# A change to a kernel

A Trainium2 kernel in raw Bass. Each change is traced through the code before it is run; then its result is given, and at the end why.

## The inputs

From the reference program:

~~~python
D_MODEL = 1024
BATCH = 1
SEQ = 512
DEPTH = 1
GRID_W = 64
CTX_LEN = 256
N_HEADS = 8
QK_NOPE_DIM = 64
QK_ROPE_DIM = 32
V_HEAD_DIM = 64
Q_LORA_RANK = 384
KV_LORA_RANK = 256
ROPE_THETA = 10000.0
CONV_DIM = 512
CONV_WIDTH = 3
D_FF = 2816
Q_BLOCK = 128
EPS = 1e-6
ATTN_DIM = N_HEADS * V_HEAD_DIM
KV_END = KV_LORA_RANK
KR_END = KV_END + QK_ROPE_DIM
Q_END = KR_END + Q_LORA_RANK
CX_END = Q_END + CONV_DIM
CB_END = CX_END + CONV_DIM
CC_END = CB_END + CONV_DIM
GA_END = CC_END + D_MODEL
GC_END = GA_END + D_MODEL
IN_COLS = GC_END
kernel_name = 'hybrid_mla_shortconv_convffn_dit_block'
_drawn_inputs = setup_inputs
def setup_inputs(seed: int = 0) -> dict:
    key = jax.random.key(seed)
    ks = jax.random.split(key, 24)
    L, D = DEPTH, D_MODEL
    def nrm(k, shape, fan_in, gain=1.0):
        return jax.random.normal(k, shape, jnp.float32) * (gain * fan_in ** -0.5)
    def norm_gain(k, shape):
        return 1.0 + 0.05 * jax.random.normal(k, shape, jnp.float32)
    def bias(k, shape):
        return 0.02 * jax.random.normal(k, shape, jnp.float32)
    return {
        'x': jax.random.normal(ks[0], (BATCH, SEQ, D), jnp.float32),
        'c': jax.random.normal(ks[1], (BATCH, D), jnp.float32),
        'ctx': jax.random.normal(ks[2], (BATCH, CTX_LEN, D), jnp.float32),
        'c_ctx': jax.random.normal(ks[3], (D,), jnp.float32),
        'w_ada': nrm(ks[4], (L, D, 6 * D), D, 0.5),
        'b_ada': bias(ks[5], (L, 6 * D)),
        'norm1_g': norm_gain(ks[6], (L, D)),
        'w_in': nrm(ks[7], (L, D, IN_COLS), D),
        'q_norm_g': norm_gain(ks[8], (L, Q_LORA_RANK)),
        'kv_norm_g': norm_gain(ks[9], (L, KV_LORA_RANK)),
        'w_uq': nrm(ks[10], (L, Q_LORA_RANK, N_HEADS * (QK_NOPE_DIM + QK_ROPE_DIM)), Q_LORA_RANK),
        'w_ukv': nrm(ks[11], (L, KV_LORA_RANK, N_HEADS * (QK_NOPE_DIM + V_HEAD_DIM)), KV_LORA_RANK),
        'conv_w': nrm(ks[12], (L, CONV_WIDTH, CONV_DIM), CONV_WIDTH),
        'conv_b': bias(ks[13], (L, CONV_DIM)),
        'w_attn_out': nrm(ks[14], (L, ATTN_DIM, D), ATTN_DIM),
        'w_conv_out': nrm(ks[15], (L, CONV_DIM, D), CONV_DIM),
        'w_o': nrm(ks[16], (L, D, D), D),
        'norm2_g': norm_gain(ks[17], (L, D)),
        'w_up': nrm(ks[18], (L, D, 2 * D_FF), D),
        'ffn_conv_w': nrm(ks[19], (L, CONV_WIDTH, 2 * D_FF), CONV_WIDTH),
        'ffn_conv_b': bias(ks[20], (L, 2 * D_FF)),
        'w_down': nrm(ks[21], (L, D_FF, D), D_FF),
        'final_g': norm_gain(ks[22], (D,)),
    }
def setup_inputs(seed=0):
    import zlib
    import numpy as np
    out = dict(_drawn_inputs(seed))
    spreads = {}
    factors = {'ctx': 8.0,
     'c_ctx': 4.159,
     'norm1_g': 3.045,
     'q_norm_g': 8.0,
     'kv_norm_g': 8.0,
     'w_uq': 4.16,
     'conv_b': 26.147,
     'norm2_g': 3.579,
     'ffn_conv_b': 8.0}
    for name, (base, spread) in spreads.items():
        noise = np.random.default_rng([zlib.crc32(name.encode()), seed]).standard_normal(out[name].shape)
        drawn = base * np.exp(spread * noise) if base else spread * noise
        out[name] = __import__('jax').numpy.asarray(drawn.astype(out[name].dtype))
    for name, factor in factors.items():
        out[name] = (out[name] * factor).astype(out[name].dtype)
    return out
~~~

## The kernel

This version passes the check below. Parts that the changes do not touch are left out, as marked.

~~~python
from contextlib import ExitStack
import numpy as np
import concourse.bass as bass
from concourse import mybir
F32 = mybir.dt.float32
F32R = mybir.dt.float32r
ACT = mybir.ActivationFunctionType
ALU = mybir.AluOpType
AX = mybir.AxisListType
P = 128
D = 1024
T = 512
C = 256
K = T + C
GRID_W = 64
HEADS = 8
NOPE, ROPE, VDIM = 64, 32, 64
QK = NOPE + ROPE
# ... lines 19 to 30 left out
DT = D // P
# ... lines 32 to 34 left out
HALVES = ((0, T // 2), (T // 2, T))
SLOTS = 4
RAW = 2
UNIT = 1024
# ... lines 39 to 48 left out
U_ADA = 0
U_KR = U_ADA + 2 * DT - 4
U_UQ = (U_KR + 2, U_KR + 3, U_KR + 5, U_KR + 6)
# ... lines 52 to 61 left out
CHUNK = 2 * P
# ... lines 63 to 66 left out
    (j, n, at, size) for j in range(1, CT) for n, size in ((0, 8), (1, 8), (2, 6)) for at in range(0, 3 * DT, size))
# ... lines 68 to 73 left out
def build(nc, x, c, ctx, c_ctx, w_ada, b_ada, norm1_g, w_in, q_norm_g, kv_norm_g, w_uq, w_ukv, conv_w,
# ... lines 75 to 77 left out
    with stack:
        def sem(name):
            return stack.enter_context(nc.semaphore(name))
        def sb(name, shape, dt=F32, scope=stack):
            return scope.enter_context(nc.sbuf_tensor(name, shape, dt))
        raw = sb("raw", [P, RAW, UNIT])
        whi = sb("whi", [P, SLOTS, UNIT], F32R)
        wlo = sb("wlo", [P, SLOTS, UNIT], F32R)
        hhi = sb("hhi", [P, DT, T], F32R)
        hlo = sb("hlo", [P, DT, T], F32R)
        work = sb("work", [P, 6, T])
        tab = sb("tab", [P, T])
# ... lines 90 to 105 left out
        chi = sb("chi", [P, DT, C], F32R, scope=early)
        clo = sb("clo", [P, DT, C], F32R, scope=early)
# ... lines 108 to 121 left out
        krot = sb("krot", [P, K], scope=cq)
        krot2 = sb("krot2", [P, T], scope=cq)
        qtmp = sb("qtmp", [P, T], scope=cq)
# ... lines 125 to 167 left out
        ps = stack.enter_context(nc.psum_tensor("ps", [P, 8, BANK], F32))
# ... lines 169 to 184 left out
        w_hi, w_lo, w_used = sem("w_hi"), sem("w_lo"), sem("w_used")
        S = {}
        def s(name):
            if name not in S:
                S[name] = sem(name)
            return S[name]
        def wait(e, semaphore, value):
            if not (isinstance(value, int) and value <= 0):
                e.wait_ge(semaphore, value)
# ... lines 194 to 199 left out
        def rows_of(w, k0, k1, c0, n):
            cols = w[:, c0:c0 + n] if isinstance(c0, int) else w[:, bass.ds(c0, n)]
            return cols.rearrange("(k p) n -> p k n", p=P)[:, k0:k1, :]
        def load(sp, u, slot, pieces):
            if isinstance(u, int) and u < U_KR + RAW:
                sp.wait_ge(s("win_lo"), DT - RAW + u - U_KR + 1)
            else:
                sp.wait_ge(w_lo, u - RAW + 1)
            if not isinstance(u, int):
# ... lines 209 to 211 left out
        def column_tile(slot, w, c0, kt=DT):
            view = raw[:, slot % RAW, 0:kt * P].rearrange("p (k n) -> p k n", n=P)
            h = kt // 2
            return [(view[:, 0:h, :], rows_of(w, 0, h, c0, P)), (view[:, h:kt, :], rows_of(w, h, kt, c0, P))]
# ... lines 216 to 219 left out
        def row_tile(slot, w, k):
            r = w[k * P:(k + 1) * P, :] if isinstance(k, int) else w[bass.ds(k * P, P), :]
            return [(raw[:, slot % RAW, 0:512], r[:, 0:512]), (raw[:, slot % RAW, 512:1024], r[:, 512:1024])]
        def arrived(e, u, slot):
            r = slot % RAW
            if isinstance(u, int) and u < U_KR:
                e.wait_ge(ada_loaded[slot], 32 * (u // SLOTS + 2))
            else:
                e.wait_ge(raw_loaded[r], 32 * ((u - r - U_KR) // RAW + 1) if isinstance(u, int) else (u - r - U_KR) * 16 + 32)
        def plain(t, slot, n=UNIT):
            return [t[:, slot, 0:n]]
        def headed_raw(slot, g):
            v = raw[:, slot % RAW, 0:g * QK].rearrange("p (g n) -> p g n", n=QK)
            r = v[:, :, NOPE:QK].rearrange("p g (a h j) -> p g a h j", a=2, h=2)
            return [v, r[:, :, :, 1, :], r[:, :, :, 0, :]]
        def headed(t, slot, g):
            v = t[:, slot, 0:g * P].rearrange("p (g n) -> p g n", n=P)
# ... lines 237 to 244 stand in the diff
                return plain(adaraw, slot), plain(whi, slot), plain(wlo, slot)
            if isinstance(u, int) and u == U_N:
                return plain(raw, slot % RAW), [nhi[:]], [nlo[:]]
# ... lines 248 to 253 stand in the diff
            rv, hv, _ = views(u, slot)
            for n, (r, h) in enumerate(zip(rv, hv)):
                ins = nc.scalar.activation(h, r, ACT.Copy)
            ins.then_inc(w_hi, 1)
        def split_lo(e, u, slot, engine=None):
            e.wait_ge(w_hi, u + 1)
            rv, hv, lv = views(u, slot)
            for r, h, l in zip(rv, hv, lv):
                ins = (engine or nc.gpsimd).tensor_tensor(out=l, in0=r, in1=h.bitcast(F32), op=ALU.subtract)
            ins.then_inc(w_lo, 1)
        def used(e, u):
            e.wait_ge(w_used, u + 1)
        def query_ready(e, h):
            if h % 2 == 0:
                e.wait_ge(s("q_ps"), h // 2 + 1)
            else:
                used(e, U_UQ[h // 2])
        flat = work[:].rearrange("p a n -> p (a n)")
        sqk = [flat[:, m * K:(m + 1) * K] for m in range(2)]
        def qval(h):
            return (qtmp[:], work[:, 3, :])[h % 2]
        def probs(g):
            if g % 3 < 2:
                return prob[:, g % 3, :]
            return flat[:, 2 * T:2 * T + K]
        kraw = flat[:, 2 * T + K:2 * T + 2 * K]
# ... lines 280 to 288 left out
        conv_y = tab[:]
# ... lines 290 to 299 left out
        def tile_of(t, slot, k, n=P):
            return t[:, slot, k * n:(k + 1) * n]
        def mm3(pe, o, l, r, start, stop):
            pe.matmul(o, l[0], r[0], start=start, stop=False)
            pe.matmul(o, l[0], r[1], start=False, stop=False)
            return pe.matmul(o, l[1], r[0], start=False, stop=stop)
        def project(pe, o, slot, hi, lo, kt=DT, k0=0, start=True, stop=True):
            for k in range(kt):
                last = mm3(pe, o, (tile_of(whi, slot, k0 + k), tile_of(wlo, slot, k0 + k)),
                           (hi[:, k, :], lo[:, k, :]), start and k == 0, stop and k == kt - 1)
            return last
# ... lines 311 to 320 left out
        def _(sp):
# ... lines 322 to 342 left out
            def ada_load(u):
                if u < 0:
                    at = 0
                else:
                    at = (u // 4 + 1) * CHUNK
# ... lines 348 to 382 left out
            sp.dma_start(tab[64:P, :], rope_tab).then_inc(s("tab_loaded"), 16)
            for n in range(2):
                u = U_KR + n
                kr = raw[:, u % RAW, 0:DT // 2 * QK].rearrange("p (k n) -> p k n", n=QK)
# ... lines 387 to 407 left out
            def load_ada2(n):
                k, g = n // 4, n % 4
                wait(sp, s("ada2_used"), n - 2)
# ... lines 411 to 422 left out
            for n, at in enumerate((2 * D, 5 * D)):
                sp.dma_start(gbc[:, n, :], b_ada[at:at + D].partition_broadcast(P)).then_inc(s("gbc_loaded"), 16)
# ... lines 425 to 454 left out
        def _(pool):
# ... lines 456 to 461 left out
            nc.gpsimd.memset(hhi[:, 0, :].bitcast(F32), 0.0).then_inc(s("idle_zero"), 1)
            nc.gpsimd.memset(chl[:].bitcast(F32), 0.0).then_inc(s("chl_zero"), 1)
            def latent_lo(k):
                pool.wait_ge(s("win_hi"), k + 1)
                for hi, lo, r in latent_parts(k):
                    ins = nc.gpsimd.tensor_tensor(out=lo, in0=r, in1=hi.bitcast(F32), op=ALU.subtract)
                ins.then_inc(s("win_lo"), 1)
# ... lines 469 to 475 stand in the diff
                nc.gpsimd.tensor_tensor(out=qlo[0:QK, h, :], in0=qval(h)[0:QK, :], in1=qhi[0:QK, h, :].bitcast(F32),
                                        op=ALU.subtract).then_inc(s("q_lo"), 1)
                if h in (1, 3, 4, 5):
                    u = {1: U_UQ[3], 3: U_CC0, 4: U_V, 5: U_N}[h]
                    split_lo(pool, u, u % SLOTS)
            pool.wait_ge(s("q_lo"), HEADS)
            def keys_split(h):
                pool.wait_ge(s("k_raw"), h // 2 * 2 + 2)
                wait(pool, s("s_ps"), TT * (h - 1))
                src = kraw[h % 2 * NOPE:(h % 2 + 1) * NOPE, :]
                if h > 0:
                    nc.gpsimd.tensor_scalar(khi[0:NOPE, h % 2, :], src, 1.0, None, ALU.mult).then_inc(s("k_hi"), 1)
                if h % 2 == 0:
                    pool.wait_ge(s("k_hi"), h + 1)
                    nc.gpsimd.tensor_tensor(out=klo[0:NOPE, 0, :], in0=src, in1=khi[0:NOPE, 0, :].bitcast(F32),
                                            op=ALU.subtract).then_inc(s("k_lo_even"), 1)
            def output_lo(h):
                r = slice((h % 2) * VDIM, (h % 2 + 1) * VDIM)
                pool.wait_ge(s("o_hi"), h + 1)
                nc.gpsimd.tensor_tensor(out=qlo[r, h // 2 * 2, :], in0=work[r, 0, :], in1=qhi[r, h // 2 * 2, :].bitcast(F32),
                                        op=ALU.subtract).then_inc(s("o_lo"), 1)
            split_lo(pool, U_CONV, U_CONV % SLOTS)
            pool.wait_ge(w_lo, U_CONV + 1)
# ... lines 499 to 502 left out
            def conv_split(g0, g1):
                for g in range(g0, g1):
                    if g in SPLIT_AT:
                        split_lo(pool, U_CONV + SPLIT_AT[g], (U_CONV + SPLIT_AT[g]) % SLOTS)
                        pool.wait_ge(w_lo, U_CONV + SPLIT_AT[g] + 1)
            def conv_lo(j):
                pool.wait_ge(s("z_hi"), j + 1)
                nc.gpsimd.tensor_tensor(out=qlo[:, 2 * j + 1, :], in0=conv_y, in1=qhi[:, 2 * j + 1, :].bitcast(F32),
                                        op=ALU.subtract).then_inc(s("z_lo"), 1)
                pool.wait_ge(s("z_lo"), j + 1)
            split_lo(pool, U_CONV + 1, (U_CONV + 1) % SLOTS)
            pool.wait_ge(w_lo, U_CONV + 2)
# ... lines 515 to 546 left out
            for t in range(TT - 1):
                pool.wait_ge(s("y_scaled"), t + 1)
                nc.gpsimd.tensor_tensor(out=yo[:, t, :], in0=yo[:, t, :], in1=fgbc[:], op=ALU.mult).then_inc(s("y_gain"), 1)
            pool.wait_ge(s("x3_sum"), 2 * TT - 1)
            nc.gpsimd.tensor_tensor(out=yo[:, TT - 1, 0:512], in0=x2[:, TT - 1, 0:512], in1=fgbc[:, 0:512],
                                    op=ALU.mult).then_inc(s("y_part0"), 1)
        @block.scalar
        def _(act):
# ... lines 555 to 561 left out
            nc.scalar.activation(chl[:, :, 0:2], cvec[:], ACT.Copy).then_inc(s("chl_hi"), 1)
            nc.scalar.activation(small[:, 31:32], eps[:, 0:1], ACT.Sqrt).then_inc(s("table"), 1)
            def upper_copy(t):
                act.wait_ge(s("xT_ps"), t + 1)
                nc.scalar.activation(xnT[:, 4:8, t * P:(t + 1) * P], ps[:, UPPER_BANK[t], :]
                                     .rearrange("p (k n) -> p k n", n=P), ACT.Copy).then_inc(s("xT_act"), 1)
            def token_rms(t):
                act.wait_ge(s(f"x_loaded{t}"), 16)
                wait(act, s("x_ssq"), t)
# ... lines 571 to 577 left out
            def mod_rows1(c_):
                used(act, 4 * c_ - 1)
                wait(act, s("cols1_ps"), c_ - 1)
                nc.scalar.activation(rows1[:], ps[0:4, 3, :], ACT.Copy).then_inc(s("rows1"), 1)
            def latent_hi(k):
                act.wait_ge(win_loaded[k % RAW], 32 * (k // RAW + 1))
                wait(act, s("win_used"), k - 2)
                for hi, lo, r in latent_parts(k):
                    ins = nc.scalar.activation(hi, r, ACT.Copy)
                ins.then_inc(s("win_hi"), 1)
            def stream_hi(n):
                k, lo, hi, to, _, g = stream(n)
                act.wait_ge(s("mods1"), 2 * k + 2)
                act.wait_ge(s("xT_dve" if k < 4 else "xT_act"), TT if n < DT else KT)
                nc.scalar.activation(to[:, k, :], xnT[:, k, lo:hi], ACT.Identity, bias=shift[:, g, k:k + 1],
# ... lines 593 to 605 left out
            for c_ in range(1, CHUNKS):
                for u in range(4 * c_ - 4, 4 * c_):
                    ada_hi(u)
                mod_rows1(c_)
                for k in (2 * c_, 2 * c_ + 1):
                    latent_hi(k)
                    stream_hi(k)
                if c_ > 1:
                    upper_copy(TT + c_ - 2)
# ... lines 615 to 621 stand in the diff
                nc.scalar.activation(kraw[:, lo:hi], ps[:, 6, 0:hi - lo], ACT.Copy).then_inc(s("k_raw"), 1)
            def keys_raw(pair):
                act.wait_ge(s("k_ps"), 2 * pair + 2)
                act.wait_ge(s("k_lo_even"), pair)
                act.wait_ge(s("k_lo_odd"), pair)
                nc.scalar.activation(kraw, wide(2 * (key_turn(pair) % 2)), ACT.Copy).then_inc(s("k_raw"), 2)
            for n in range(4):
                stream_hi(DT + n)
            for m in range(QT):
                act.wait_ge(s("lat_ps"), m + 1)
                nc.scalar.activation(work[:, 3 + m, :], ps[:, m, :], ACT.Square).then_inc(s("p_sq"), 1)
                nc.scalar.activation(cqhi[:, m, :], ps[:, m, :], ACT.Copy, scale=prm[:, R_QG + m:R_QG + m + 1]).then_inc(s("cq_hi"), 1)
                if m < 2:
                    stream_hi(DT + 4 + 2 * m)
# ... lines 636 to 641 stand in the diff
            for m in range(KVT):
                nc.scalar.activation(ckraw[:, m, :], wide(4 + 2 * m), ACT.Copy).then_inc(s("p_raw"), 1)
            split_hi(act, U_CX0, U_CX0 % SLOTS)
            def latent_rms():
                act.wait_ge(s("stat_ps"), 1)
                nc.scalar.activation(q_rms, ps[:, 6, 0:TT], ACT.Sqrt, bias=eps[:, 0:1], scale=1.0 / QR).then_inc(s("q_rms"), 1)
                nc.scalar.activation(k_rms, ps[:, 6, 8:8 + KT], ACT.Sqrt, bias=eps[:, 0:1], scale=1.0 / KVR).then_inc(s("k_rms"), 1)
                nc.scalar.activation(small[:, 31:32], eps[:, 0:1], ACT.Exp).then_inc(s("table"), 1)
                split_hi(act, U_UQ[2], U_UQ[2] % SLOTS)
            def conv_x_copy(j):
                used(act, conv_unit(j, 0))
                wait(act, s("c_tap"), 2 * j)
                nc.scalar.activation(conv_x(j), ps[:, 7, :], ACT.Copy).then_inc(s("c_x"), 1)
            def conv_mid(j):
                act.wait_ge(s("c_prod"), j + 1)
                wait(act, s("z_lo"), j)
                nc.scalar.activation(conv_y, conv_x(j), ACT.Identity, bias=prm[:, R_CB + j:R_CB + j + 1],
                                     scale=prm[:, R_CW + CT + j:R_CW + CT + j + 1]).then_inc(s("c_mid"), 1)
            def conv_hi(j):
                act.wait_ge(s("c_z"), j + 1)
                act.wait_ge(s("s_ps"), TT * (2 * j + 2))
                nc.scalar.activation(qhi[:, 2 * j + 1, :], conv_y, ACT.Copy).then_inc(s("z_hi"), 1)
            for h in range(HEADS):
                query_ready(act, h)
                wait(act, s("q_lo"), h - 1)
                nc.scalar.activation(qval(h)[0:NOPE, :], ps[0:NOPE, QUERY_BANK[h % 3], :], ACT.Copy).then_inc(s("q_nope"), 1)
                act.wait_ge(s("q_rope"), 3 * h + 3)
                act.wait_ge(s("q_nope"), h + 1)
                nc.scalar.activation(qhi[0:QK, h, :], qval(h)[0:QK, :], ACT.Copy).then_inc(s("q_hi"), 1)
# ... lines 671 to 674 left out
                if h in (1, 3, 4, 5):
                    u = {1: U_UQ[3], 3: U_CC0, 4: U_V, 5: U_N}[h]
                    split_hi(act, u, u % SLOTS)
                if 4 <= h < 4 + KVT:
                    act.wait_ge(s("ck_t"), h - 3)
                    nc.scalar.activation(ckhi[:, h - 4, :], ckraw[:, h - 4, :], ACT.Copy).then_inc(s("ck_hi"), 1)
            for n in range(2):
                split_hi(act, U_CONV + n, (U_CONV + n) % SLOTS)
            for kt in range(KT):
# ... lines 684 to 687 left out
                if kt == 3:
                    act.wait_ge(s("k_raw"), 2)
                    nc.scalar.activation(khi[0:NOPE, 0, :], kraw[0:NOPE, :], ACT.Copy).then_inc(s("k_hi"), 1)
# ... lines 691 to 693 left out
                if kt < KT - 1:
                    act.wait_ge(s("v_ps"), kt + 1)
                else:
                    used(act, U_V)
                nc.scalar.activation(vs[:, kt, :, 0:VDIM], ps[:, VALUE_BANK[kt], :].rearrange("p (h n) -> p h n", n=VDIM),
                                     ACT.Copy).then_inc(s("v_hi"), 1)
            def exps(g):
                act.wait_ge(s("nbias"), g + 1)
                wait(act, s("t_ps"), g - 2)
                nc.scalar.activation(probs(g), wide(2 * (turn(g) % 2)), ACT.Exp, bias=neg_bias(g), scale=q_scale[:, g % TT:g % TT + 1],
                                     accum_out=exp_sum(g)).then_inc(s("p_exp"), 1)
            def output_part(h):
                r = slice((h % 2) * VDIM, (h % 2 + 1) * VDIM)
                act.wait_ge(s("pv_ps"), 2 * h + 2)
                wait(act, s("o_lo"), h - 1)
                nc.scalar.activation(work[r, 0, :], ps[VDIM:P, 6, :], ACT.Copy).then_inc(s("o_part"), 1)
            def output_hi(h):
                r = slice((h % 2) * VDIM, (h % 2 + 1) * VDIM)
                act.wait_ge(s("o_val"), h + 1)
                nc.scalar.activation(qhi[r, h // 2 * 2, :], work[r, 0, :], ACT.Copy).then_inc(s("o_hi"), 1)
            exps(0)
            exps(1)
            for g in range(HEADS * TT):
# ... lines 717 to 720 left out
                wait(act, s("pv_ps"), g // 2 - 1)
                nc.scalar.activation(pthi[:, 0:4, t * P:(t + 1) * P], ps[:, 4, :].rearrange("p (k n) -> p k n", n=P),
                                     ACT.Copy).then_inc(s("pt_hi"), 1)
                act.wait_ge(s("t_ps"), g + 1)
                nc.scalar.activation(pthi[:, 4:KT, t * P:(t + 1) * P], ps[:, 5, 0:K - 4 * P].rearrange("p (k n) -> p k n", n=P),
                                     ACT.Copy).then_inc(s("pt_hi"), 1)
# ... lines 727 to 776 left out
            def h2_hi(n, i):
                k = H2_ORDER[i]
                lo, hi = HALVES[n]
# ... lines 780 to 849 left out
            nc.scalar.activation(yo[:, t, 0:512], yo[:, t, 0:512], ACT.Copy, scale=small[:, 8 + t:9 + t]).then_inc(s("y_act"), 1)
        @block.vector
        def _(dve):
            dve.wait_ge(s("chl_hi"), 1)
            nc.vector.tensor_tensor(out=chl[:, :, 2:4], in0=cvec[:], in1=chl[:, :, 0:2].bitcast(F32), op=ALU.subtract).then_inc(s("chl_lo"), 1)
            nc.vector.tensor_tensor(out=sel[:], in0=ident[0:4, 0:2], in1=ident[0:4, 2:4], op=ALU.add).then_inc(s("sel"), 1)
# ... lines 856 to 859 left out
            def token_norm(t):
# ... lines 861 to 863 left out
                nc.vector.tensor_scalar(xt[:, t % TT, :], xt[:, t % TT, :], small[:, 24 + t:25 + t], None, ALU.mult).then_inc(s("x_norm"), 1)
            def ada_lo(u):
                split_lo(dve, u, u % SLOTS, nc.vector)
            def mods1(c_):
# ... lines 868 to 871 left out
                for j in range(2):
                    k = 2 * c_ + j
                    nc.vector.tensor_scalar(shift[:, :, k], ps[:, 3, 2 * j:2 * j + 2], prm[:, R_BADA + k:R_BADA + k + 1], None,
                                            ALU.add).then_inc(s("mods1"), 1)
                    nc.vector.tensor_scalar(gain[:, 0:2, k], ps[:, 3, 4 + 2 * j:6 + 2 * j], prm[:, R_N1 + k:R_N1 + k + 1],
                                            gain0[:, k:k + 1], ALU.mult, ALU.add).then_inc(s("mods1"), 1)
            def stream_value(n):
                k, lo, hi, _, _, g = stream(n)
                dve.wait_ge(s("mods1"), 2 * k + 2)
                dve.wait_ge(s("xT_dve" if k < 4 else "xT_act"), TT if n < DT else KT)
                nc.vector.tensor_scalar(ht[:, n % 2, 0:hi - lo], xnT[:, k, lo:hi], gain[:, g, k:k + 1],
                                        shift[:, g, k:k + 1], ALU.mult, ALU.add).then_inc(s("h_t"), 1)
            def stream_lo(n):
                k, lo, hi, src, dst, _ = stream(n)
                dve.wait_ge(s("h_t"), n + 1)
                dve.wait_ge(s("h_hi"), n + 1)
                nc.vector.tensor_tensor(out=dst[:, k, :], in0=ht[:, n % 2, 0:hi - lo], in1=src[:, k, :].bitcast(F32),
                                        op=ALU.subtract).then_inc(s("h_lo"), 1)
# ... lines 890 to 898 left out
            nc.vector.scalar_tensor_tensor(out=gain0[:], in0=prm[:, R_BADA + DT:R_BADA + 2 * DT], scalar=1.0, in1=prm[:, R_N1:R_N1 + DT],
                                           op0=ALU.add, op1=ALU.mult).then_inc(s("gain0"), 1)
# ... lines 901 to 921 left out
                stream_lo(n)
            for m in range(QT):
                dve.wait_ge(s("cq_hi"), m + 1)
                nc.vector.scalar_tensor_tensor(out=cqlo[:, m, :], in0=ps[:, m, :], scalar=prm[:, R_QG + m:R_QG + m + 1],
                                               in1=cqhi[:, m, :].bitcast(F32), op0=ALU.mult, op1=ALU.subtract).then_inc(s("cq_lo"), 1)
                if m >= 1:
# ... lines 928 to 949 stand in the diff
                dve.wait_ge(s("v_hi"), kt + 1)
                nc.vector.tensor_tensor(out=vs[:, kt, :, VDIM:], in0=ps[:, VALUE_BANK[kt], :].rearrange("p (h n) -> p h n", n=VDIM),
                                        in1=vs[:, kt, :, 0:VDIM].bitcast(F32), op=ALU.subtract).then_inc(s("v_lo"), 1)
            def keys_lo(h):
                dve.wait_ge(s("k_hi"), h + 1)
                nc.vector.tensor_tensor(out=klo[0:NOPE, 1, :], in0=kraw[NOPE:P, :], in1=khi[0:NOPE, 1, :].bitcast(F32),
                                        op=ALU.subtract).then_inc(s("k_lo_odd"), 1)
            for h in range(HEADS):
                r1, r2 = ps[NOPE:QK, QUERY_BANK[h % 3], :], work[NOPE:QK, 5, :]
                query_ready(dve, h)
                wait(dve, s("q_rope"), 3 * h)
                for n, (r, at) in enumerate(((r1, NOPE), (r2, QK))):
                    nc.vector.tensor_tensor(out=r, in0=ps[at:at + ROPE, QUERY_BANK[h % 3], :], in1=tab[at:at + ROPE, :],
                                            op=ALU.mult).then_inc(s("q_rope"), 1)
                dve.wait_ge(s("q_rope"), 3 * h + 2)
                wait(dve, s("q_lo"), h - 1)
                if h == 1:
                    dve.wait_ge(s("stat_ps"), 1)
                nc.vector.tensor_tensor(out=qval(h)[NOPE:QK, :], in0=r1, in1=r2, op=ALU.add).then_inc(s("q_rope"), 1)
                if h == 1:
# ... lines 970 to 974 left out
                    nc.vector.tensor_scalar(q_scale, q_scale, SCALE, None, ALU.mult).then_inc(s("q_rinv"), 1)
                if h in (1, 2):
                    rotary_key_split(h - 1)
                if 3 <= h < 3 + KVT:
                    m = h - 3
                    dve.wait_ge(s("k_spread"), 1)
                    nc.vector.scalar_tensor_tensor(out=ckraw[:, m, :], in0=ckraw[:, m, :], scalar=prm[:, R_KVG + m:R_KVG + m + 1],
                                                   in1=wide(4), op0=ALU.mult, op1=ALU.mult).then_inc(s("ck_t"), 1)
                if h in (5, 6):
                    m = h - 5
                    dve.wait_ge(s("ck_hi"), m + 1)
                    nc.vector.tensor_tensor(out=cklo[:, m, :], in0=ckraw[:, m, :], in1=ckhi[:, m, :].bitcast(F32),
                                            op=ALU.subtract).then_inc(s("ck_lo"), 1)
            def conv_product(j):
                used(dve, conv_unit(j, 1))
                dve.wait_ge(s("c_x"), j + 1)
                nc.vector.tensor_tensor(out=conv_x(j), in0=ps[:, 7, :], in1=conv_x(j), op=ALU.mult).then_inc(s("c_prod"), 1)
            def conv_taps(j):
                dve.wait_ge(s("c_mid"), j + 1)
                nc.vector.scalar_tensor_tensor(out=conv_y[:, 1:T], in0=conv_x(j)[:, 0:T - 1], scalar=prm[:, R_CW + j:R_CW + j + 1],
                                               in1=conv_y[:, 1:T], op0=ALU.mult, op1=ALU.add).then_inc(s("c_tap"), 1)
                dve.wait_ge(s("c_tap"), 2 * j + 1)
                nc.vector.scalar_tensor_tensor(out=conv_y[:, 0:T - 1], in0=conv_x(j)[:, 1:T],
                                               scalar=prm[:, R_CW + 2 * CT + j:R_CW + 2 * CT + j + 1],
                                               in1=conv_y[:, 0:T - 1], op0=ALU.mult, op1=ALU.add).then_inc(s("c_tap"), 1)
            def conv_gate(j):
                dve.wait_ge(s("c_tap"), 2 * j + 2)
                used(dve, conv_unit(j, 2))
                nc.vector.tensor_tensor(out=conv_y, in0=ps[:, 7, :], in1=conv_y, op=ALU.mult).then_inc(s("c_z"), 1)
# ... lines 1004 to 1006 left out
            def maxima(g):
                dve.wait_ge(s("s_ps"), g + 1)
                wait(dve, s("p_exp"), g - 3)
# ... lines 1010 to 1012 left out
                nc.vector.tensor_tensor(out=neg_bias(g), in0=top, in1=q_scale[:, g % TT:g % TT + 1], op=ALU.mult).then_inc(s("nbias"), 1)
            def normalize(g):
# ... lines 1015 to 1017 left out
                nc.vector.tensor_scalar(probs(g), probs(g), inv_sum(g), None, ALU.mult).then_inc(s("p_norm"), 1)
            def output_value(h):
                r = slice((h % 2) * VDIM, (h % 2 + 1) * VDIM)
                dve.wait_ge(s("o_part"), h + 1)
                nc.vector.tensor_tensor(out=work[r, 0, :], in0=ps[0:VDIM, 6, :], in1=work[r, 0, :], op=ALU.add).then_inc(s("o_val"), 1)
# ... lines 1023 to 1109 left out
            def h2_lo(n, i):
                k = H2_ORDER[i]
                lo, hi = HALVES[n]
# ... lines 1113 to 1179 left out
        def _(pe):
# ... lines 1181 to 1189 left out
            def unit(u):
                pe.wait_ge(w_lo, u + 1)
# ... lines 1192 to 1204 left out
            def mod_sums(u):
                c_, n = u // 4 + 1, u % 4
                unit(u)
                if n == 0:
                    wait(pe, s("rows1"), c_ - 1)
# ... lines 1210 to 1214 left out
                last.then_inc(w_used, 1)
            def first_mods(n):
                pe.wait_ge(ada_loaded[n], 32)
                for i in range(2):
                    for m in range(4):
                        at = i * T + m * P
# ... lines 1221 to 1261 left out
            for c_ in range(CHUNKS):
# ... lines 1263 to 1266 left out
                    for u in range(4 * c_, 4 * c_ + 4):
                        mod_sums(u)
                    latents(2 * c_ + 1, (0,) if c_ else (3,))
                    mod_columns(c_ + 1)
                    latents(2 * c_ + 1, (1, 2, 3, 4) if c_ else (4,))
                else:
# ... lines 1273 to 1285 stand in the diff
            for k in range(DT):
                u = U_KR + k // 4
                pe.wait_ge(s("h_lo"), DT + k + 1)
                for m in range(KVT):
                    last = mm3(pe, ps[:, 5 + 2 * m, 0:C], tuple(t[:, k, m * P:(m + 1) * P] for t in (lkhi, lklo)),
# ... lines 1291 to 1298 stand in the diff
                pe.wait_ge(s("q_sum"), QT - 1)
                for t in range(TT):
                    pe.matmul(ps[:, 6, t:t + 1], work[:, 3, t * P:(t + 1) * P], ones[:, 0:1], start=True, stop=True)
                pe.wait_ge(s("k_ssq"), 1)
                for t in range(KT):
                    last = pe.matmul(ps[:, 6, 8 + t:9 + t], sqk[0][:, t * P:(t + 1) * P], ones[:, 0:1], start=True, stop=True)
                last.then_inc(s("stat_ps"), 1)
# ... lines 1306 to 1311 left out
            def conv_piece(j, n, at, count):
                u = conv_unit(j, n)
                if at == 0:
# ... lines 1315 to 1319 left out
                for i in range(at, at + count):
                    k, term = i // 3, i % 3
                    last = pe.matmul(ps[:, 7, :], tile_of(wlo if term == 2 else whi, u % SLOTS, k),
                                     (hlo if term == 1 else hhi)[:, k, :], start=i == 0, stop=i == 3 * DT - 1)
                if at + count == 3 * DT:
                    last.then_inc(w_used, 1)
            pe.wait_ge(s("cq_lo"), QT)
# ... lines 1327 to 1333 stand in the diff
                for k in range(QT):
                    w = tuple(t[:, slot, (2 * k + h % 2) * P:(2 * k + h % 2 + 1) * P] for t in (whi, wlo))
                    last = mm3(pe, ps[:, QUERY_BANK[h % 3], :], w, (cqhi[:, k, :], cqlo[:, k, :]), k == 0, k == QT - 1)
                last.then_inc(s("q_ps") if h % 2 == 0 else w_used, 1)
                if h == 1:
                    pe.wait_ge(s("p_raw"), KVT)
                    latent_sums()
# ... lines 1341 to 1346 left out
            def keys(pair, part):
                lo, hi = ((0, T), (T, K))[part]
                if pair == 0:
                    wait(pe, s("k_raw"), part)
                    o = ps[:, 6, 0:hi - lo]
                else:
                    o = ps[:, 2 * (key_turn(pair) % 2) + part, 0:hi - lo]
                    if part == 0:
                        turn_free(pe, key_turn(pair))
                for k in range(KVT):
                    w = tuple(t[:, k * 512 + pair * P:k * 512 + (pair + 1) * P] for t in (nhi, nlo))
                    last = mm3(pe, o, w, (ckhi[:, k, lo:hi], cklo[:, k, lo:hi]), k == 0, k == KVT - 1)
# ... lines 1359 to 1365 stand in the diff
                wait(pe, s("v_lo"), kt - 3 if kt >= 4 else 0)
                for k in range(KVT):
                    last = mm3(pe, ps[:, VALUE_BANK[kt], :], (ckhi[:, k, kt * P:(kt + 1) * P], cklo[:, k, kt * P:(kt + 1) * P]),
                               (tile_of(whi, slot, k, 512), tile_of(wlo, slot, k, 512)), k == 0, k == KVT - 1)
                if kt < KT - 1:
                    last.then_inc(s("v_ps"), 1)
                else:
                    last.then_inc(w_used, 2)
# ... lines 1374 to 1379 left out
            values(2)
            keys(0, 1)
            for kt in range(3, KT):
                values(kt)
            def scores(g):
                h, t = g // TT, g % TT
# ... lines 1386 to 1392 stand in the diff
                pe.wait_ge(s(("k_lo_even", "k_lo_odd")[h % 2]), h // 2 + 1)
                q = tuple(x_[0:QK, h, t * P:(t + 1) * P] for x_ in (qhi, qlo))
                for bank, lo, hi in ((1, T, K), (0, 0, T)):
                    last = mm3(pe, ps[:, 2 * (turn(g) % 2) + bank, 0:hi - lo], q,
                               (khi[0:QK, h % 2, lo:hi], klo[0:QK, h % 2, lo:hi]), True, True)
                last.then_inc(s("s_ps"), 1)
            def transposes(g):
# ... lines 1400 to 1402 left out
                for half, lo, hi in ((0, 0, 4), (1, 4, KT)):
                    wait(pe, s("pt_lo" if half else "pt_lo0"), g)
                    for kt in range(lo, hi):
                        last = pe.transpose(ps[:, 4 + half, (kt - lo) * P:(kt - lo + 1) * P], probs(g)[:, kt * P:(kt + 1) * P], ident[:])
                    last.then_inc(s("t_ps" if half else "t_ps0"), 1)
            def output(h, half, part):
                pe.wait_ge(s("pt_lo"), TT * h + 2 * half + 2)
                wait(pe, s("o_val"), h)
                q = slice(half * 2 * P, (half + 1) * 2 * P)
                for kt in range(3 * part, 3 * part + 3):
                    for n, p_ in enumerate((pthi, ptlo)):
                        last = pe.matmul(ps[:, 6, q], vs[:, kt, h, :], p_[:, kt, q], start=kt == 0 and n == 0,
                                         stop=kt == KT - 1 and n == 1)
# ... lines 1416 to 1441 left out
            def gate_rows():
                pe.wait_ge(s("ada2_used"), 4 * DT)
                pe.wait_ge(s("m_prod"), 2 * DT - 2)
                for n, at in enumerate((0, 512, 3 * D, 3 * D + 512)):
                    pe.matmul(ps[:, n, :], ones[:], adacc[:, at:at + 512], start=True, stop=True).then_inc(s("gbc_ps"), 1)
            for d in range(DT):
# ... lines 1448 to 1454 left out
                wait(pe, s("m_prod"), 2 * d - 2)
                for n in range(2):
                    m = 3 * d + n
                    unit(U_MERGE + m)
                    project(pe, ps[:, b + n, :], m % SLOTS, hhi, hlo).then_inc(w_used, 1)
# ... lines 1460 to 1471 left out
                last.then_inc(w_used, 1)
# ... lines 1473 to 1580 left out
    for a, at in enumerate((t // GRID_W, t % GRID_W)):
# ... lines 1582 to 1598 left out
        args.append(nc.dram_tensor(name, a.shape, mybir.dt.from_np(a.dtype), kind="ExternalInput").ap())
# ... lines 1600 to 1603 left out
~~~

## The check

Each version is built for the chip and then run in the instruction-level simulator with its race detector on. The run must end, and the outputs must be finite and agree with the reference within bounds. A version can fail by a data race, a semaphore race, a deadlock, NaN or inf, wrong values, a read of memory that it has not written, or a refusal by the build. The simulator fills memory that was never written with NaN and refuses most reads of bytes that still belong to an earlier tile.

## Change 1, to the kernel above

~~~diff
--- before.py
+++ after.py
@@ -237,8 +237,6 @@
             r = v[:, :, QK:P].rearrange("p g (a h j) -> p g a h j", a=2, h=2)
             return [v[:, :, 0:QK], r[:, :, :, 0, :], r[:, :, :, 1, :]]
         def views(u, slot):
-            if isinstance(u, int) and U_KR <= u < U_KR + 2:
-                return headed_raw(slot, DT // 2), headed(whi, slot, DT // 2), headed(wlo, slot, DT // 2)
             if isinstance(u, int) and u in U_UQ:
                 return headed_raw(slot, 2 * QT), headed(whi, slot, 2 * QT), headed(wlo, slot, 2 * QT)
             if isinstance(u, int) and u < U_KR:
@@ -248,6 +246,31 @@
             if isinstance(u, int) and U_O + SLOTS <= u < U_UP:
                 return plain(raw, slot % RAW), plain(ohi, slot), plain(olo, slot)
             return plain(raw, slot % RAW), plain(whi, slot), plain(wlo, slot)
+        def key_tiles(t, slot):
+            return t[:, slot, 0:DT // 2 * P].rearrange("p (k n) -> p k n", n=P)
+        def key_parts(v, at):
+            r = v[:, :, at + ROPE:at + 2 * ROPE].rearrange("p g (a h j) -> p g a h j", a=2, h=2)
+            return [v[:, :, at:at + ROPE], r[:, :, :, 0, :], r[:, :, :, 1, :]]
+        def key_hi(act, u, slot):
+            arrived(act, u, slot)
+            wait(act, w_used, u - SLOTS + 1)
+            for r, h in zip(headed_raw(slot, DT // 2), key_parts(key_tiles(whi, slot), NOPE)):
+                if h.shape[-1] == ROPE:
+                    r = r[:, :, NOPE:QK]
+                ins = nc.scalar.activation(h, r, ACT.Copy)
+            ins.then_inc(w_hi, 1)
+            act.wait_ge(w_hi, u + 1)
+            nc.scalar.activation(key_tiles(wlo, slot)[:, :, NOPE:P], key_tiles(whi, slot)[:, :, NOPE:P], ACT.Copy).then_inc(s("kr_both"), 1)
+        def key_lo(pool, u, slot):
+            wait(pool, w_used, u - SLOTS + 1)
+            nc.gpsimd.memset(key_tiles(whi, slot)[:, :, 0:NOPE].bitcast(F32), 0.0).then_inc(s("kr_zero"), 1)
+            pool.wait_ge(w_hi, u + 1)
+            pool.wait_ge(s("kr_zero"), u - U_KR + 1)
+            for r, h, l in zip(headed_raw(slot, DT // 2), key_parts(key_tiles(whi, slot), NOPE), key_parts(key_tiles(wlo, slot), 0)):
+                if h.shape[-1] == ROPE:
+                    r = r[:, :, NOPE:QK]
+                ins = nc.gpsimd.tensor_tensor(out=l, in0=r, in1=h.bitcast(F32), op=ALU.subtract)
+            ins.then_inc(w_lo, 1)
         def split_hi(act, u, slot, free=None):
             arrived(act, u, slot)
             wait(act, w_used, u - SLOTS + 1 if free is None else free)
@@ -469,7 +492,9 @@
             for k in range(DT):
                 latent_lo(k)
             pool.wait_ge(w_lo, U_KR)
-            for u in range(U_KR, U_UQ[2] + 1):
+            for u in range(U_KR, U_KR + 2):
+                key_lo(pool, u, u % SLOTS)
+            for u in range(U_KR + 2, U_UQ[2] + 1):
                 split_lo(pool, u, u % SLOTS)
             for h in range(HEADS):
                 pool.wait_ge(s("q_hi"), h + 1)
@@ -615,7 +640,7 @@
                 if c_ < 3:
                     token_rms(TT + c_ - 1)
             for u in (U_KR, U_KR + 1):
-                split_hi(act, u, u % SLOTS)
+                key_hi(act, u, u % SLOTS)
             def first_keys_raw(part):
                 lo, hi = ((0, T), (T, K))[part]
                 act.wait_ge(s("k_ps"), part + 1)
@@ -636,6 +661,9 @@
                     stream_hi(DT + 5 + 2 * m)
             for u in U_UQ[0:2]:
                 split_hi(act, u, u % SLOTS)
+            used(act, U_KR + 1)
+            nc.scalar.activation(krot2[NOPE:P, :], ps[0:NOPE, 3, :], ACT.Copy).then_inc(s("kr_low"), 1)
+            nc.scalar.activation(qtmp[NOPE:P, 0:C], ps[0:NOPE, 0, 0:C], ACT.Copy).then_inc(s("kr_low"), 1)
             for m in range(KVT):
                 act.wait_ge(s("lat_ps"), QT + KVT + m + 1)
                 nc.scalar.activation(sqk[m], wide(4 + 2 * m), ACT.Square).then_inc(s("p_sq"), 1)
@@ -928,22 +956,24 @@
                     dve.wait_ge(s("p_sq"), m + 1)
                     wait(dve, s("q_sum"), m - 1)
                     nc.vector.tensor_tensor(out=work[:, 3, :], in0=work[:, 3, :], in1=work[:, 3 + m, :], op=ALU.add).then_inc(s("q_sum"), 1)
-            dve.wait_ge(s("kr_ps"), 1)
-            dve.wait_ge(s("tab_loaded"), 16)
-            kr, tmp = krot[NOPE:QK, :], krot2[NOPE:QK, :]
-            kr_ps, kr_ctx = ps[:, 3, :], ps[:, 0, 0:C]
-            nc.vector.tensor_tensor(out=kr_ps[NOPE:QK, :], in0=kr_ps[NOPE:QK, :], in1=tab[NOPE:QK, :], op=ALU.mult).then_inc(s("kr"), 1)
             dve.wait_ge(s("p_sq"), QT + 2)
             nc.vector.tensor_tensor(out=sqk[0], in0=sqk[0], in1=sqk[1], op=ALU.add).then_inc(s("k_ssq"), 1)
             used(dve, U_KR + 1)
-            nc.vector.tensor_tensor(out=tmp, in0=kr_ps[QK:P, :], in1=tab[QK:P, :], op=ALU.mult).then_inc(s("kr"), 1)
-            nc.vector.tensor_copy(kr[:, T:K], kr_ctx[NOPE:QK, :]).then_inc(s("kr"), 1)
-            dve.wait_ge(s("kr"), 3)
-            nc.vector.tensor_tensor(out=kr[:, 0:T], in0=kr_ps[NOPE:QK, :], in1=tmp, op=ALU.add).then_inc(s("kr"), 1)
+            dve.wait_ge(s("tab_loaded"), 16)
+            dve.wait_ge(s("kr_low"), 2)
+            kr, low = krot[NOPE:QK, :], krot2[NOPE:P, :]
+            kr_ps = ps[NOPE:P, 3, :]
+            nc.vector.tensor_tensor(out=kr_ps, in0=kr_ps, in1=low, op=ALU.add).then_inc(s("kr"), 1)
+            nc.vector.tensor_tensor(out=kr[:, T:K], in0=ps[NOPE:QK, 0, 0:C], in1=qtmp[NOPE:QK, 0:C], op=ALU.add).then_inc(s("kr"), 1)
+            dve.wait_ge(s("kr"), 2)
+            nc.vector.tensor_tensor(out=krot2[QK:P, :], in0=ps[QK:P, 3, :], in1=tab[QK:P, :], op=ALU.mult).then_inc(s("kr"), 1)
+            nc.vector.tensor_tensor(out=ps[NOPE:QK, 3, :], in0=ps[NOPE:QK, 3, :], in1=tab[NOPE:QK, :], op=ALU.mult).then_inc(s("kr"), 1)
+            dve.wait_ge(s("kr"), 4)
+            nc.vector.tensor_tensor(out=kr[:, 0:T], in0=ps[NOPE:QK, 3, :], in1=krot2[QK:P, :], op=ALU.add).then_inc(s("kr"), 1)
             def rotary_key_split(b):
-                dve.wait_ge(s("kr"), 4)
+                dve.wait_ge(s("kr"), 5)
                 nc.vector.tensor_copy(khi[NOPE:QK, b, :], kr).then_inc(s("kr"), 1)
-                dve.wait_ge(s("kr"), 5 + 2 * b)
+                dve.wait_ge(s("kr"), 6 + 2 * b)
                 nc.vector.tensor_tensor(out=klo[NOPE:QK, b, :], in0=kr, in1=khi[NOPE:QK, b, :].bitcast(F32),
                                         op=ALU.subtract).then_inc(s("kr"), 1)
             def value_lo(kt):
@@ -1273,13 +1303,17 @@
                     latents(2 * c_ + 1, every)
                 if c_ in (1, 2):
                     token_columns(TT + c_ - 1)
+            def key_pair(o, slot, k, hi, lo):
+                at = slice(k % 4 * P, (k % 4 + 1) * P)
+                pe.matmul(o, wlo[:, slot, at], hi[:, k, :], start=k == 0, stop=False)
+                return pe.matmul(o, whi[:, slot, at], lo[:, k, :], start=False, stop=k == DT - 1)
             pe.wait_ge(s("mods1"), 2 * DT)
             for n in range(2):
                 u = U_KR + n
                 unit(u)
-                last = project(pe, ps[:, 3, :], u % SLOTS, hhi[:, 4 * n:4 * n + 4, :], hlo[:, 4 * n:4 * n + 4, :], kt=DT // 2,
-                               start=n == 0, stop=n == 1)
-            last.then_inc(s("kr_ps"), 1)
+                pe.wait_ge(s("kr_both"), n + 1)
+                for k in range(4 * n, 4 * n + 4):
+                    key_pair(ps[:, 3, :], u % SLOTS, k, hhi, hlo)
             pe.wait_ge(s("xT_dve"), KT)
             pe.wait_ge(s("xT_act"), KT)
             pe.wait_ge(s("cq_lo"), 1)
@@ -1291,8 +1325,7 @@
                                (chi[:, k, :], clo[:, k, :]), k == 0, k == DT - 1)
                     if k == DT - 1:
                         last.then_inc(s("lat_ps"), 1)
-                last = mm3(pe, ps[:, 0, 0:C], (tile_of(whi, u % SLOTS, k % 4), tile_of(wlo, u % SLOTS, k % 4)),
-                           (chi[:, k, :], clo[:, k, :]), k == 0, k == DT - 1)
+                last = key_pair(ps[:, 0, 0:C], u % SLOTS, k, chi, clo)
                 if k % 4 == 3:
                     last.then_inc(w_used, 1)
             def latent_sums():
@@ -1327,7 +1360,7 @@
             for h in range(HEADS):
                 unit(U_UQ[h // 2])
                 if h == 2:
-                    pe.wait_ge(s("kr"), 3)
+                    pe.wait_ge(s("kr"), 5)
                 wait(pe, s("q_rope"), 3 * (h - 2))
                 wait(pe, s("q_nope"), h - 2)
                 slot = U_UQ[h // 2] % SLOTS
@@ -1359,7 +1392,7 @@
                 last.then_inc(s("k_ps"), 1)
             pe.wait_ge(s("ck_lo"), KVT)
             pe.wait_ge(s("ck_t"), KVT)
-            pe.wait_ge(s("kr"), 4)
+            pe.wait_ge(s("kr"), 5)
             unit(U_V)
             def values(kt):
                 slot = U_V % SLOTS
@@ -1386,7 +1419,7 @@
                 turn_free(pe, turn(g))
                 if g == 0:
                     pe.wait_ge(s("q_lo"), HEADS)
-                    pe.wait_ge(s("kr"), 8)
+                    pe.wait_ge(s("kr"), 9)
                     pe.wait_ge(s("v_lo"), KT - 2)
                 if g == 1:
                     pe.wait_ge(s("v_lo"), KT - 1)
~~~

### Trace

1. Hunks in order.
 - `views`: the U_KR branch goes. New `key_tiles`, `key_parts`, `key_hi`, `key_lo`; they touch whi, wlo, raw, w_hi, w_lo, w_used, kr_zero, kr_both.
 - Pool: units 12 and 13 use `key_lo`, then `split_lo` from 14.
 - Scalar: `key_hi` for 12 and 13; after U_UQ[0:2], two copies from banks 3 and 0 into krot2 and qtmp (kr_low).
 - Vector: rotary key block rewritten, kr now counts 5 then 9.
 - Tensor: `key_pair` replaces `project` and one `mm3`; kr_ps goes; kr waits become 5, 5, 9.

2. Constants. DT = 8, so U_KR = 16 - 4 = 12 and U_UQ = (14, 15, 17, 18). With SLOTS = 4, unit 12 is slot 0 and unit 13 slot 1; raw slots are 0 and 1. Each unit holds four tiles of 128 columns, 512 in all.

3. Layout. `key_parts(key_tiles(whi, slot), NOPE)` gives columns 64:96 and, from 96:128, two views of [P, 4, 2, 8]. `headed_raw` gives [P, 4, 96] and two views of the same [P, 4, 2, 8]. The test `h.shape[-1] == ROPE` is true only for the first, where `r[:, :, NOPE:QK]` is [P, 4, 32]. The halves swap as they did through `headed`. `key_parts(..., 0)` on wlo gives 0:32 and 32:64, so shapes match on all three passes.

4. Is every stationary column written? whi 0:64 by the Pool memset, 64:128 by three activations. wlo 0:64 by three subtractions, 64:128 by the activation copy of whi. That is all 128 columns of each tile; nothing unwritten is read. The memset goes through `.bitcast(F32)`, a four-byte view, as do the printed hhi and chl memsets.

5. Arithmetic. wlo against hi gives rows 0:64 = lo·hi and rows 64:128 = hi·hi. whi against lo gives rows 0:64 = 0 and rows 64:128 += hi·lo. Adding rows 0:64 to rows 64:128 restores the three terms of `mm3`. Start is set at k = 0 on the first matmul, stop at k = 7 on the second. Bank 3 runs k = 0..3 from unit 12 and 4..7 from unit 13; slices use k % 4, so 0:512. In bank 0 the group stays open while banks 5 + 2m receive theirs. The PSUM page of the Trainium skill puts the clearing region within one bank, so other banks' starts do not disturb it.

6. Overwrite of slots. For u = 12 both `key_hi` and `key_lo` wait w_used >= 9, so unit 8 in slot 0 has been consumed; for u = 13 it is 10. ACT's write to wlo 64:128 is behind the same wait. Can Pool and ACT touch the same bytes meanwhile? The memset is on 0:64 and the activations on 64:128; the later whi accesses by both are reads. The wlo writes are disjoint halves.

7. Reads after writes. Pool waits w_hi >= u + 1, set by the last of three activations, and kr_zero >= 1, then 2. ACT waits w_hi >= u + 1 before its copy. PE waits w_lo >= u + 1 through `unit` and kr_both >= 1, then 2. The w_lo increment comes after Pool's own kr_zero wait, so it also covers the memset. Raw slot 0 is reloaded for unit 14 only at w_lo >= 13, after both raw readers. Each new semaphore has one incrementing engine, and w_lo passes from vector to Pool after the kept `pool.wait_ge(w_lo, U_KR)`.

8. Does removal of kr_ps lose an order? Both new readers of bank 3 wait `used(..., U_KR + 1)`, w_used >= 14. That increment sits on the k = 7 bank 0 matmul, issued after every bank 3 matmul; the TensorE page says matmuls complete in program order. No printed line still waits kr_ps.

9. Deadlock through the new ACT wait? Before w_used 14, PE needs h_lo up to 16, hence `stream_hi` through DT + 7. ACT issues 8 to 11 in `range(4)` and 12 to 15 in the m < 2 trips, ahead of the wait. It also needs cq_lo >= 1, which follows cq_hi, also ahead. DVE now waits p_sq >= 5 before w_used and kr_low; ACT produces kr_low and then p_sq, needing from DVE only what comes earlier. The chain is acyclic. PE's stat matmuls, which need k_ssq, come after w_used 14.

10. Are krot2 and qtmp free when ACT writes them? Both are [P, 512], so krot2[64:128, :] and qtmp[64:128, 0:256] fit. The scope arrangement is left out. Any chi, clo or latent weight readers on PE have finished at w_used 14, and the stream reads preceding h_lo 16 have too. qtmp is next written by DVE at 64:96 for h = 0, after DVE's own read, whose completion it has awaited through kr >= 2; ACT's head 0 write is on partitions 0:64.

11. DVE block. Op 1 adds ps[64:128, 3] and krot2[64:128] in place; op 2 forms kr[:, T:K] from bank 0 and qtmp. Wait kr >= 2. Op 3 writes krot2[96:128], already read by op 1; op 4 scales ps[64:96]. Wait 4. Op 5 adds ps[64:96] and krot2[96:128]. Each has one PSUM input and one SBUF input, so neither the two-PSUM limit nor the quadrant rule for two SBUF inputs on the Trainium skill's VectorE page applies. Output is fp32. tab_loaded is waited before tab is read.

12. Counts. b = 0: copy makes 6, wait 6, subtract makes 7. b = 1: wait 8, subtract makes 9. `scores(0)` waits 9. Values wait 5, when all bank 3 reads are over.

13. Bank conflicts. ACT reads banks 3 and 0 before kr_low 2; DVE starts only after that. PE's next possible write of bank 0 or 3 in the head loop: h = 2 now waits kr >= 5, past every DVE access. The numbers in QUERY_BANK are left out, but heads 0 and 1 had no kr wait before either, while DVE was on banks 3 and 0 in that same span. That alone does not settle it: in the old code h = 2 waited kr >= 3, which covered the bank 0 copy but not the fourth op's bank 3 read; so head 2 fits bank 0, and heads 0 and 1 fit banks 1 and 2, freed by the printed cq_lo wait. The constant itself is unseen.

14. Forecast. No fault was found on the printed lines. The riskiest access is ACT's read of banks 3 and 0 with its writes to krot2 and qtmp; `used(act, U_KR + 1)` and `dve.wait_ge(s("kr_low"), 2)` close it. The rest of the risk is in the unseen bank constants and scopes. A pass is expected.

Verdict before the run: it passes the check (chance of passing: 85 in 100).

### Result

The version passed the check. It also gave the right result on a Trainium2 chip.

## Why change 1 passed

A near version failed with a semaphore race:

~~~text
SemaphoreRace: PE (I-3591) waits for semaphore $142 kr_both >= 2, which can be met by Activation (I-980) (incremented it to 2) and also by Pool (I-574) (incremented it to 3): on hardware the wait may pass after either.
~~~

From that version to this one:

~~~diff
--- before.py
+++ after.py
@@ -264,6 +264,7 @@
         def key_lo(pool, u, slot):
             wait(pool, w_used, u - SLOTS + 1)
-            nc.gpsimd.memset(key_tiles(whi, slot)[:, :, 0:NOPE].bitcast(F32), 0.0).then_inc(s("kr_both"), 1)
+            nc.gpsimd.memset(key_tiles(whi, slot)[:, :, 0:NOPE].bitcast(F32), 0.0).then_inc(s("kr_zero"), 1)
             pool.wait_ge(w_hi, u + 1)
+            pool.wait_ge(s("kr_zero"), u - U_KR + 1)
             for r, h, l in zip(headed_raw(slot, DT // 2), key_parts(key_tiles(whi, slot), NOPE), key_parts(key_tiles(wlo, slot), 0)):
                 if h.shape[-1] == ROPE:
@@ -1311,5 +1312,5 @@
                 u = U_KR + n
                 unit(u)
-                pe.wait_ge(s("kr_both"), 2 * n + 2)
+                pe.wait_ge(s("kr_both"), n + 1)
                 for k in range(4 * n, 4 * n + 4):
                     key_pair(ps[:, 3, :], u % SLOTS, k, hhi, hlo)
~~~

The tight spot is the handoff of units 12 and 13 to the tensor engine. Pool zeroes `whi` columns 0:64 and subtracts into `wlo` 0:64; Activation fills `wlo` 64:128.

In the near version the Pool memset and the Activation copy both increment `kr_both`, and the tensor engine waits for `2 * n + 2`. For n = 0 that means 2, but after unit 12's subtractions nothing holds Pool's unit 13 memset behind Activation's unit 12 copy. Two memsets could make 2 while that copy is unfinished. The message says this in its own terms: Activation's increment to 2 or Pool's to 3 can meet the wait. I-980 is likely the unit 12 copy and I-574 the unit 13 memset.

The passing version counts the memset in `kr_zero`. `kr_both` then has one incrementing engine, so `pe.wait_ge(s("kr_both"), n + 1)` means n + 1 copies done. The memset still reaches the tensor engine: `pool.wait_ge(s("kr_zero"), u - U_KR + 1)` stands before the subtractions whose last one increments `w_lo`, which `unit(u)` awaits.

The rule behind the message, for increments of 1 such as these: an increment that a `>=` wait did not count must be ordered after that wait or after the increments that it counted; Pool's unit 13 memset was ordered after neither. The near version on a chip: not run.

The trace in hindsight. Step 7 decided it: one incrementing engine per new semaphore, and `w_lo` covering the memset through the `kr_zero` wait.

Step 9's statement that Activation needs from the vector engine "only what comes earlier" rests partly on left-out `stream_lo` trips. Step 10 rests on left-out scopes. Step 13 infers which banks heads 0 to 2 use, since `QUERY_BANK` is not printed. The pass shows no deadlock or race there in the simulator, and the chip run gave the right result; neither prints the constants.

Step 14 names the bank 3 and 0 reads as riskiest, whereas the near version broke on `kr_both`, which step 7 had closed.

To carry over. When two engines prepare parts of one operand, check that a counted wait cannot be met by one engine running a trip ahead; if one part moves to its own semaphore, check that some remaining wait of the reader still covers it.
